# A change to a kernel

A Trainium2 kernel in Tile. Each change is traced through the code before it is run; then its result is given, and at the end why.

## The inputs

From the reference program:

~~~python
D_MODEL = 1024
BATCH = 1
SEQ = 2048
DEPTH = 1
DEC_BATCH = 1
DEC_SEQ = 64
PAST_LEN = 512
CHUNK = 64
D_A = D_MODEL
D_B = D_MODEL
D_MIX = D_A + D_B
CONV_A_W = 3
CONV_B_W = 4
SSM_HEADDIM = 64
SSM_HEADS = D_B // SSM_HEADDIM
SSM_GROUPS = 4
D_STATE = 128
D_XBC = D_B + 2 * SSM_GROUPS * D_STATE
SPLITS = [D_A, D_A, D_A, D_A, D_B, D_XBC, SSM_HEADS]
D_IN_PROJ = sum(SPLITS)
EPS = 1e-5
kernel_name = "hybrid_shortconv_ssd_stream_step"
_first_inputs = setup_inputs
_narrow_inputs = setup_inputs
~~~

The reference program's inputs, by name, type and shape:

~~~text
x_prompt: float32 [1, 2048, 1024]
x_sample: float32 [1, 64, 1024]
state_conv_a: float32 [1, 1, 2, 1024]
state_conv_b: float32 [1, 1, 3, 2048]
state_ssm: float32 [1, 1, 16, 64, 128]
c_prompt: float32 [1, 1024]
c_sample: float32 [1, 1024]
w_mod: float32 [1, 1024, 3072]
b_mod: float32 [1, 3072]
norm_in_w: float32 [1, 1024]
w_in: float32 [1, 1024, 7184]
conv_a_w: float32 [1, 3, 1024]
norm_a_w: float32 [1, 1024]
conv_b_w: float32 [1, 4, 2048]
conv_b_b: float32 [1, 2048]
dt_bias: float32 [1, 16]
a_log: float32 [1, 16]
d_skip: float32 [1, 16]
norm_b_w: float32 [1, 1024]
w_out: float32 [1, 2048, 1024]
norm_f_w: float32 [1024]
~~~

## The kernel

This version passes the check below. Parts that the changes do not touch are left out, as marked.

~~~python
from collections import deque
from contextlib import ExitStack
import concourse.bass as bass
import concourse.tile as tile
from concourse import mybir
from concourse._compat import with_exitstack
F32 = mybir.dt.float32
F32R = mybir.dt.float32r
AF = mybir.ActivationFunctionType
ALU = mybir.AluOpType
D = 1024
NP_TOK = 2048
NS_TOK = 64
NTOK = NP_TOK + NS_TOK
KT = D // 128
NCH = 17
NH = 16
EPS = 1e-5
PASS = ((0, 512, ((0, 512),)), (1024, 544, ((0, 272), (272, 272))))
PRODS = ("A11", "S1", "S2", "S4", "S3", "A12", "A22")
COL_B, COL_C, COL_H, COL_G, COL_Z, COL_X, COL_DT = 0, 1024, 2048, 3072, 4096, 5120, 7168
@with_exitstack
def kernel_body(
# ... lines 24 to 26 left out
    w_mod, b_mod, norm_in_w, w_in, conv_a_w, norm_a_w, conv_b_w, conv_b_b,
    dt_bias, a_log, d_skip, norm_b_w, w_out, norm_f_w, consts,
    y_prompt, y_sample, conv_a_p, conv_b_p, ssm_p, conv_a_s, conv_b_s, ssm_s,
):
    nc = tc.nc
    PE, ACT, DVE, POOL, SP = nc.tensor, nc.scalar, nc.vector, nc.gpsimd, nc.sync
    x_prompt, x_sample = x_prompt[0], x_sample[0]
    w_mod, w_in, w_out = w_mod[0], w_in[0], w_out[0]
    y_prompt, y_sample = y_prompt[0], y_sample[0]
    def tile_rows(ap):
        return ap.rearrange("k (t p) -> (k t) p", p=128)
    def pool(stack, name, bufs=1, **kw):
        return stack.enter_context(tc.tile_pool(name=name, bufs=bufs, **kw))
    dram = pool(ctx, "dram", space=bass.MemoryType.DRAM)
    xb_d = dram.tile([NCH, 128, 2, 8, 128], F32, tag="xb_d", name="xb_d")
    z_d = dram.tile([NCH, 128, 8, 128], F32, tag="z_d", name="z_d")
    va_d = dram.tile([NCH, 128, 8, 128], F32, tag="va_d", name="va_d")
    r_d = dram.tile([NCH * NH, 128], F32, tag="r_d", name="r_d")
    g_d = dram.tile([2, D], F32, tag="g_d", name="g_d")
# ... lines 46 to 51 stand in the diff
    ident, umask = cst[:, 0:128], cst[:, 128:256]
    ones = const.tile([128, 128], F32, tag="ones", name="ones")
    par = const.tile([128, 128], F32, tag="par", name="par")
    ini = const.tile([128, 80], F32, tag="ini", name="ini")
    stash = const.tile([128, 128], F32, tag="stash", name="stash")
    scol = const.tile([128, KT, 2], F32, tag="scol", name="scol")
    bcol = const.tile([128, KT, 2], F32, tag="bcol", name="bcol")
    cvec = const.tile([128, 2, KT], F32, tag="cvec", name="cvec")
    dcol = const.tile([128, 8], F32, tag="dcol", name="dcol")
    dt_t = const.tile([128, NCH, NH], F32, tag="dt_t", name="dt_t")
    acum = const.tile([128, NCH, NH], F32, tag="acum", name="acum")
    dend = const.tile([128, NCH, NH], F32, tag="dend", name="dend")
    cdec = const.tile([128, NCH, NH], F32, tag="cdec", name="cdec")
# ... lines 65 to 80 left out
    def rsqrt_mean(ss, n, out):
        ms = stats.tile([128, 1], F32, tag="ms", name="ms")
        DVE.tensor_scalar(out=ms[:n], in0=ss, scalar1=1.0 / D, scalar2=EPS, op0=ALU.mult, op1=ALU.add)
        POOL.tensor_tensor(out=out, in0=ms[:n], in1=mhalf[:n], op=ALU.pow)
    wo = {}
    def phase_project():
        stack = ExitStack()
        psum = pool(stack, "ps1", bufs=1, space=bass.MemoryType.PSUM, reuse_waits="tile")
        hstack = ExitStack()
        ring = [4, 5, 6, 7]
        def bank(no=None):
            if no is None:
                no = ring.pop(0)
                ring.append(no)
            return psum.tile([128, 512], F32, tag=f"bank{no}", name=f"bank{no}")
        for no in range(8):
            bank(no)
        lp = pool(stack, "lp", bufs=1, reuse_waits="tile")
        top = mix["top"] = pool(ctx, "top", bufs=1, side="right", reuse_waits="tile")
# ... lines 100 to 106 stand in the diff
        def after(fn, tags=(), wait=1):
            later.append((now[0] + wait, frozenset(tags), fn))
        def run_later():
            for _ in range(len(later)):
                item = later.popleft()
                if item[0] <= now[0]:
                    item[2]()
                else:
                    later.append(item)
        def run_bg(credit):
            while bg and credit > 0 and bg[0][0] <= now[0]:
# ... lines 118 to 133 left out
        def row(i, shape, name, dtype=F32):
            flush(i)
            return (top if 2 <= i <= 5 else lp).tile(shape, dtype, tag=f"row{i}", name=name)
        hq = {}
        def h_tile(q, half):
            hq[q] = [home[q].tile([128, 4, half], F32R, tag=f"{kind}{q}", name=f"{kind}{q}") for kind in ("hi", "lo")]
            return hq[q]
        def split(src, hi, lo):
            ACT.copy(out=hi, in_=src)
            DVE.tensor_tensor(out=lo, in0=src, in1=hi.bitcast(F32), op=ALU.subtract)
        home = {}
        for q in ("A22", "A12", "A11"):
            home[q] = hs1
            h_tile(q, 544)
        for i in (0, 1, 6, 7, 2, 3, 5, 4):
            row(i, [128, 1152 if i in (2, 3) else 1094], f"row{i}_")
        for _ in range(2):
            lp.tile([128, 4, 2], F32, tag="ss", name="ss", bufs=2)
            lp.tile([128, 4], F32, tag="ms4", name="ms4", bufs=2)
        lp.tile([128, 2, 4, 2], F32, tag="mcol", name="mcol")
        lp.tile([128, NH], F32, tag="dtb", name="dtb")
        lp.tile([128, NH], F32, tag="alog", name="alog")
        pad(lp, "pad_l", 64)
        pad(top, "pad_t", 192)
        def raw_pair():
            return [top.tile([128, 4, 256], F32, tag=f"raw{i}", name="raw", bufs=2) for i in range(2)]
# ... lines 160 to 162 left out
        def load_rows(chunks, rows):
            out = []
            for i, (c, r) in enumerate(zip(chunks, rows)):
                t = row(r, [128, D], "xt")
                n = 128 if c < 16 else 64
                SP.dma_start(out=t[:n], in_=x_prompt[c * 128:c * 128 + 128, :] if c < 16 else x_sample)
                out.append((i * 128, n, t))
            return out
        def x_sums(xs, ss, i0=0, i1=4):
            for i, (off, n, t) in list(enumerate(xs))[i0:i1]:
                for h in range(2):
                    junk = lp.tile([128, 544], F32, tag="junk", name="junk")
                    ACT.activation(out=junk[:n, 0:512], in_=t[:n, h * 512:(h + 1) * 512], func=AF.Square,
                                   accum_out=ss[:n, i, h:h + 1])
        def x_ss():
            return lp.tile([128, 4, 2], F32, tag="ss", name="ss", bufs=2)
        def x_scale(xs, ss, whole=False):
            w, n = len(xs), xs[0][1]
            ms = lp.tile([128, 4], F32, tag="ms4", name="ms4", bufs=2)
            if not whole:
                DVE.tensor_tensor(out=ms[:n, 0:w], in0=ss[:n, 0:w, 0], in1=ss[:n, 0:w, 1], op=ALU.add)
            DVE.tensor_scalar(out=ms[:n, 0:w], in0=ss[:n, 0:w, 0] if whole else ms[:n, 0:w], scalar1=1.0 / D, scalar2=EPS, op0=ALU.mult, op1=ALU.add)
            POOL.tensor_tensor(out=ms[:n, 0:w], in0=ms[:n, 0:w], in1=mhalf[:n].to_broadcast([n, w]), op=ALU.pow)
            for i, (off, m, t) in enumerate(xs):
                DVE.tensor_scalar(out=t[:m], in0=t[:m], scalar1=ms[:m, i:i + 1], scalar2=None, op0=ALU.mult)
        def turn_x(xs, k):
            pt = bank()
            for off, n, t in xs:
                PE.transpose(pt[:, off:off + n], t[:n, k * 128:(k + 1) * 128], ident[:n, :n])
            return pt
        SRC = ((0, 0), (0, 1), (0, 0), (1, 1), None, (1, 0), (1, 0))
        wstate = {}
        def w_load(g):
            if g >= len(work):
                return
            raw = raw_pair()
            col = work[g][0]
            for i in range(2):
                SP.dma_start(out=raw[i], in_=w_in[512 * i:512 * i + 512, col:col + 256].rearrange("(k p) f -> p k f", p=128))
            wstate[g] = {"raw": raw, "w": {}}
        def quarter(raw, i, j):
            return raw[i][:, :, 128 * j:128 * j + 128]
        def sub(out, a, b):
            DVE.tensor_tensor(out=out, in0=a, in1=b, op=ALU.subtract)
        def w_src(g, j):
            st = wstate[g]
            return st["t3"] if SRC[j] is None else quarter(st["raw"], *SRC[j])
        def w_hi(g, j):
            w = lp.tile([128, 2, 4, 128], F32R, tag=f"w{j}", name=f"w{j}")
            wstate[g]["w"][j] = w
            ACT.copy(out=w[:, 0], in_=w_src(g, j))
        def w_lo(g, j):
            w = wstate[g]["w"][j]
            sub(w[:, 1], w_src(g, j), w[:, 0].bitcast(F32))
            st = wstate[g]
            raw = st["raw"]
# ... lines 219 to 233 left out
        def product(p, g, s):
            q = PRODS[s]
            w = wstate[g]["w"][s]
            hi, lo = hq[q]
# ... lines 238 to 254 left out
        def evac(p, g, s):
            half = PASS[p][1]
# ... lines 257 to 272 left out
        def spill(dst, t, p, gap):
            c0 = 8 * p
# ... lines 275 to 291 left out
        def x_pair(t0):
# ... lines 293 to 303 left out
            def done(p, f):
                t, r = t0 + f, kind["rows"][f]
                n = 1091 if p else 1024
                if t < 8:
                    half, slot = t // 4, t % 4
                else:
                    g = (t - 8) % 4
                    half, slot = g // 2, (4 if t < 12 else 6) + g % 2
                def dst(c0, c1, m):
                    return xb_d[c0:c1, :, half, slot, 0:m].rearrange("c p t -> p c t")
                held = {}
                tags = (2 + f, 4 + f)
                def first():
                    held["acc"] = row(4 + f, [128, 1094], "acc")
                    DVE.tensor_scalar(out=held["acc"][:, 0:n], in0=r[:, 0:n], scalar1=cb_w(0, t), scalar2=None, op0=ALU.mult)
                    if p == 0:
                        POOL.tensor_copy(out=carry_b[:, t, :], in_=r[:, 1024:1027])
                    else:
                        st = stash[:, 0:96].rearrange("p (q s t) -> p q s t", q=2, s=3)
                        POOL.tensor_copy(out=st[:, 0, :, t], in_=r[:, 1024:1027])
                        POOL.tensor_copy(out=st[:, 1, :, t], in_=r[:, 1091:1094])
                    for k in (3, 2, 1):
                        bg.appendleft((0, 1.3, frozenset(tags), lambda k=k: tap(k)))
                def tap(k):
                    acc = held["acc"]
                    DVE.scalar_tensor_tensor(out=acc[:, 0:n], in0=r[:, k:k + n], scalar=cb_w(k, t),
                                             in1=acc[:, 0:n], op0=ALU.mult, op1=ALU.add)
                    if k == 3:
                        after(fin, (4 + f,))
                def fin():
                    acc = held["acc"]
                    ACT.activation(out=acc[:, 0:n], in_=acc[:, 0:n], func=AF.Silu, bias=cb_b(t), scale=1.0)
# ... lines 336 to 339 left out
        def a_pairs(t0):
            held = {}
            def c_begin(p):
                kc["rows"] = held["c"] = [row(f, [128, 1094], "c_row") for f in range(2)]
            def h_begin(p):
                kh["rows"] = []
                for f in range(2):
                    u, t = row(6 + f, [128, 1094], "u_row"), t0 + f
                    kh["rows"].append(u)
                    if p == 0:
                        POOL.memset(u[:, 0:2], 0.0)
                    else:
                        POOL.tensor_copy(out=u[:, 0:2], in_=carry_a[:, t, :])
                        POOL.tensor_copy(out=u[:, 1026:1028], in_=ini[:, 0:16].rearrange("p (s t) -> p s t", t=8)[:, :, t])
            def h_done(p, f):
# ... lines 355 to 360 left out
                def tap(k):
                    if k == 0:
                        DVE.tensor_scalar(out=c[:, 0:n], in0=u[:, 0:n], scalar1=ca_w(0, t), scalar2=None, op0=ALU.mult)
                        if p == 0:
                            POOL.tensor_copy(out=carry_a[:, t, :], in_=u[:, 1024:1026])
                        else:
                            st = stash[:, 96:128].rearrange("p (q s t) -> p q s t", q=2, s=2)
                            POOL.tensor_copy(out=st[:, 0, :, t], in_=u[:, 1024:1026])
                            POOL.tensor_copy(out=st[:, 1, :, t], in_=u[:, 1090:1092])
                        return
                    DVE.scalar_tensor_tensor(out=c[:, 0:n], in0=u[:, k:k + n], scalar=ca_w(k, t),
                                             in1=c[:, 0:n], op0=ALU.mult, op1=ALU.add)
# ... lines 373 to 375 left out
            def gb_begin(kind, name):
                def begin(p):
                    kind["rows"] = [row(6 + f, [128, 1094], name) for f in range(2)]
                    if p:
                        for r in kind["rows"]:
                            POOL.memset(r[:, 1024:1026], 0.0)
# ... lines 382 to 391 left out
            def dst(f):
                def at(c0, c1, m):
                    return va_d[c0:c1, :, t0 + f, 0:m].rearrange("c p t -> p c t")
# ... lines 395 to 401 left out
            def b_last(f):
                c = held["c"][f]
                def part(ps, o, n, sample):
# ... lines 405 to 412 left out
                return part, store
            kc = {"base": 0, "gap": 2, "begin": c_begin, "done": lambda p, f: None}
            kh = {"base": 2, "gap": 2, "begin": h_begin, "done": h_done}
            kg = {"base": 0, "gap": 2, "done": g_done}
            kb = {"base": 0, "gap": 2, "done": b_done, "last": b_last}
            kg["begin"] = gb_begin(kg, "g_row")
            kb["begin"] = gb_begin(kb, "b_row")
            return [(col + t0 * 128, k) for col, k in ((COL_C, kc), (COL_H, kh), (COL_G, kg), (COL_B, kb))]
        def dt_parts():
            held = {}
            nn = NCH * NH
# ... lines 424 to 468 stand in the diff
                da, e, q, sr = (tp[:, i] for i in range(4))
                held["da"] = da
                ACT.activation(out=e, in_=dt_t, func=AF.Abs)
                ACT.activation(out=e, in_=e, func=AF.Exp, scale=-1.0)
                ACT.activation(out=av, in_=av, func=AF.Exp)
                def one():
                    DVE.tensor_scalar(out=q, in0=e, scalar1=2.0, scalar2=None, op0=ALU.add)
                    DVE.reciprocal(out=q, in_=q)
                def two():
                    DVE.tensor_tensor(out=e, in0=e, in1=q, op=ALU.mult)
                    DVE.tensor_tensor(out=q, in0=e, in1=e, op=ALU.mult)
                    DVE.tensor_scalar(out=sr, in0=q, scalar1=2.0 / 15, scalar2=2.0 / 13, op0=ALU.mult, op1=ALU.add)
                def term(m):
                    DVE.tensor_tensor(out=sr, in0=sr, in1=q, op=ALU.mult)
                    DVE.tensor_scalar(out=sr, in0=sr, scalar1=2.0 / m, scalar2=None, op0=ALU.add)
                def end():
                    DVE.tensor_tensor(out=e, in0=e, in1=sr, op=ALU.mult)
                    DVE.scalar_tensor_tensor(out=flat(dt_t), in0=flat(dt_t), scalar=0.0, in1=flat(e), op0=ALU.max, op1=ALU.add)
                    DVE.tensor_scalar(out=av, in0=av, scalar1=-1.0, scalar2=None, op0=ALU.mult)
                    DVE.tensor_tensor(out=da, in0=dt_t, in1=av.unsqueeze(1).to_broadcast([128, NCH, NH]), op=ALU.mult)
# ... lines 489 to 494 left out
            def decays(r):
                flush(r)
                da = flat(held["da"])
                pc, pl = bank(), bank()
                PE.matmul(pc[:, 0:nn], umask, da, start=True, stop=True)
                PE.matmul(pl[:, 0:nn], ones, da, start=True, stop=True)
                DVE.tensor_copy(out=flat(acum), in_=pc[:, 0:nn])
                DVE.tensor_tensor(out=flat(dend), in0=pl[:, 0:nn], in1=flat(acum), op=ALU.subtract)
                ACT.activation(out=flat(dend), in_=flat(dend), func=AF.Exp)
                ACT.activation(out=flat(cdec), in_=pl[:, 0:nn], func=AF.Exp)
            def turn(r):
                pt = bank()
                at = row(r, [128, 3, 128], "acum_t")
                for j, n in enumerate((128, 128, 16)):
                    PE.transpose(pt[:n, j * 128:(j + 1) * 128], flat(acum)[:, j * 128:j * 128 + n], ident)
                DVE.tensor_copy(out=at[:, 0:2, :], in_=pt[:, 0:256].rearrange("p (j t) -> p j t", t=128))
# ... lines 511 to 517 stand in the diff
                gb = gate_held["gb"] = row(4, [128, 256], "gb")
                for j in range(4):
                    SP.dma_start(out=gb[32 * j:32 * j + 2, 0:256], in_=b_mod[:, 2 * D + j * 256:2 * D + (j + 1) * 256]
                                 .partition_broadcast(2).rearrange("p o n -> p (o n)"))
            raw = row(r, [128, D], "raw_gate")
            SP.dma_start(out=raw, in_=w_mod.rearrange("(p k) n -> p k n", k=KT)[:, k, 2 * D:3 * D])
            gate_held[k] = raw
        def gate_part(k):
            raw = gate_held.pop(k)
            if k == 0:
                gate_held["no"] = ring.pop(0)
                gate_held["ps"] = bank(gate_held["no"])
            ps = gate_held["ps"]
            for j in range(4):
                PE.matmul(ps[32 * j:32 * j + 2, 0:256], cvec[:, :, k], raw[:, j * 256:(j + 1) * 256],
                          start=(k == 0), stop=(k == KT - 1))
            if k == KT - 1:
                gb = gate_held["gb"]
                for j in range(4):
                    q, col = slice(32 * j, 32 * j + 2), slice(j * 256, (j + 1) * 256)
                    DVE.tensor_tensor(out=gb[q, 0:256], in0=ps[q, 0:256], in1=gb[q, 0:256], op=ALU.add)
                    SP.dma_start(out=g_d[:, col], in_=gb[q, 0:256])
                ring.append(gate_held["no"])
        def load_state():
            it = gate_held["state"] = row(4, [128, 8, 128], "ssm_in")
            SP.dma_start(out=it, in_=state_ssm[0, 0].rearrange("(t e) q n -> (e q) t n", e=2))
        def turn_state():
            it = gate_held["state"]
            ot = row(5, [128, 8, 128], "ssm_t")
            for hf in range(2):
                pt = bank()
                for j in range(4):
                    PE.transpose(pt[:, j * 128:(j + 1) * 128], it[:, 4 * hf + j, :], ident)
                DVE.tensor_copy(out=ot[:, 4 * hf:4 * hf + 4, :], in_=pt.rearrange("p (j t) -> p j t", t=128))
            SP.dma_start(out=s0_d, in_=ot.rearrange("p j t -> p (j t)"))
        def sample_parts():
            c, n, held = 16, NS_TOK, {}
            sq = stats.tile([128, 2, NS_TOK], F32, tag="sqvah", name="sqs", bufs=1)
            def load(hf):
                v = [row(2 + i, [128, 1024], f"smp{i}") for i in range(4)]
# ... lines 558 to 574 left out
            def decay(hf):
                rb = held["rb"]
                r2 = rb.rearrange("p (j e) t -> p j e t", e=2)
                for e in range(2):
                    q = slice(64 * e, 64 * e + 64)
                    ACT.activation(out=held["et"][q], in_=r2[q, :, e, :], func=AF.Exp)
                for h in range(8):
                    ACT.activation(out=rb[:n, h, :], in_=rb[:n, h, :], func=AF.Relu, scale=-1.0,
                                   bias=acum[:n, c, 8 * hf + h:8 * hf + h + 1])
                ACT.activation(out=rb[:n], in_=rb[:n], func=AF.Exp, scale=-1.0)
            def ssd1(hf):
                xb, lt, bc, xd, xe = (held[k] for k in ("xb", "rb", "bc", "xd", "xe"))
                h0 = 8 * hf
                px, pb = bank(), bank()
                px4 = px.rearrange("p (s t) -> p s t", t=128)
                pb4 = pb.rearrange("p (s t) -> p s t", t=128)
                for g in range(2):
                    PE.matmul(pb4[:n, 2 + g, 0:n], xb[:, 4 + g, :], xb[:, 6 + g, :], start=True, stop=True)
                for g in range(2):
                    PE.transpose(pb4[:n, g, :], xb[:, 4 + g, :], ident)
                for j in range(4):
                    PE.transpose(px4[:n, j, :], xb[:, j, :], ident)
                ACT.copy(out=bc[:n, 0:2, :], in_=pb4[:n, 0:2, :])
                DVE.tensor_tensor(out=bc[:n, 2:4, 0:n], in0=pb4[:n, 2:4, 0:n],
                                  in1=umask[:n, 0:n].unsqueeze(1).to_broadcast([n, 2, n]), op=ALU.mult)
                DVE.tensor_tensor(out=xd[:n], in0=px[:n].rearrange("p (h q) -> p h q", q=64),
                                  in1=dt_t[:n, c, h0:h0 + 8].unsqueeze(2).to_broadcast([n, 8, 64]), op=ALU.mult)
                for g in range(2):
                    DVE.tensor_tensor(out=lt[:n, 4 * g:4 * g + 4, :], in0=lt[:n, 4 * g:4 * g + 4, :],
                                      in1=bc[:n, 2 + g, 0:n].unsqueeze(1).to_broadcast([n, 4, n]), op=ALU.mult)
                DVE.tensor_tensor(out=xe[:n], in0=xd[:n],
                                  in1=dend[:n, c, h0:h0 + 8].unsqueeze(2).to_broadcast([n, 8, 64]), op=ALU.mult)
            def ssd2(hf):
                xb, lt, bc, xd, xe, st = (held[k] for k in ("xb", "rb", "bc", "xd", "xe", "st"))
                py, po, ps = held["p"] = bank(), bank(), bank()
                py4, po4 = (t.rearrange("p (s t) -> p s t", t=128) for t in (py, po))
                for j in range(4):
                    for e in range(2):
                        PE.matmul(py4[64 * e:64 * e + 64, j, 0:n], xd[:n, 2 * j + e, :], lt[:n, 2 * j + e, :],
                                  start=True, stop=True)
                for j in range(4):
                    PE.matmul(po4[:, j, 0:n], st[:, j * 128:(j + 1) * 128], xb[:, 6 + j // 2, :], start=True, stop=True)
                for g in range(2):
                    PE.matmul(ps[:, g * 256:(g + 1) * 256], bc[:n, g, :],
                              xe[:n, 4 * g:4 * g + 4, :].rearrange("p h q -> p (h q)"), start=True, stop=True)
            def join(hf):
# ... lines 621 to 624 left out
                for j in range(4):
                    DVE.scalar_tensor_tensor(out=xb[:, j, :], in0=xb[:, j, :], scalar=dcol[:, 4 * hf + j:4 * hf + j + 1],
                                             in1=py4[:, j, 0:n], op0=ALU.mult, op1=ALU.add)
                DVE.tensor_tensor(out=et, in0=po4[:, :, 0:n], in1=et, op=ALU.mult)
                DVE.tensor_tensor(out=y, in0=y, in1=et, op=ALU.add)
                DVE.tensor_tensor(out=zt, in0=y, in1=zt, op=ALU.mult)
                DVE.tensor_tensor(out=st.rearrange("p (h q) -> p h q", q=64), in0=st.rearrange("p (h q) -> p h q", q=64),
                                  in1=cdec[:, c, h0:h0 + 8].unsqueeze(2).to_broadcast([128, 8, 64]), op=ALU.mult)
                DVE.tensor_tensor(out=st, in0=ps, in1=st, op=ALU.add)
                SP.dma_start(out=vb_d[:, 4 * hf:4 * hf + 4, :], in_=zt)
                ACT.activation(out=et, in_=zt, func=AF.Square)
                DVE.tensor_reduce(out=sq[:, hf, :], in_=et.rearrange("p s t -> p t s"), axis=mybir.AxisListType.X, op=ALU.add)
            def store(hf):
                pt = bank()
                for j in range(4):
                    PE.transpose(pt[:, j * 128:(j + 1) * 128], held["st"][:, j * 128:(j + 1) * 128], ident)
                ACT.copy(out=held["ot"], in_=pt)
                SP.dma_start(out=ssm_s[0, 0].rearrange("(t e) q n -> (e q) t n", e=2)[:, 4 * hf:4 * hf + 4, :],
                             in_=held["ot"].rearrange("p (j t) -> p j t", t=128))
                if hf:
                    pr = bank()
                    for i in range(2):
                        PE.matmul(pr[:n, 0:1], sq[:, i, :], ones[:, 0:1], start=(i == 0), stop=(i == 1))
                    rsqrt_mean(pr[:n, 0:1], n, rbs[:n])
            return load, decay, ssd1, ssd2, join, store
        zs = [z_pair(2 * i) for i in range(4)]
        xs_ = [x_pair(2 * i) for i in range(8)]
        as_ = [a_pairs(2 * i) for i in range(4)]
        mixed = [[], []]
        for g in range(2):
            for i in range(4):
                mixed[0] += [as_[g][i], xs_[4 * g + i]]
                mixed[1] += [xs_[4 * g + i], as_[g][i]]
        tail = as_[2] + as_[3]
        work = [zs[0]] + mixed[0] + tail + zs[1:] + zs + mixed[1] + tail
        NP0 = 28
# ... lines 661 to 676 stand in the diff
        def store_h(t, k0, o, n):
            SP.dma_start(out=hs_d[:, k0:k0 + t.shape[1], o:o + n], in_=t[:, :, 0:n])
        def sample_x():
            xin["s"] = load_rows([16], [2])
            xin["ss"] = x_ss()
            x_sums(xin["s"], xin["ss"])
        def sample_h():
            (off, n, t), = xin["s"]
            pt = bank()
            for k in range(KT):
                PE.transpose(pt[:, k * 64:(k + 1) * 64], t[:n, k * 128:(k + 1) * 128], ident[:n, :n])
            o = row(3, [128, KT, 64], "h_s")
            for k in range(KT):
                ACT.activation(out=o[:, k, :], in_=pt[:, k * 64:(k + 1) * 64], func=AF.Identity,
                               scale=scol[:, k, 1:2], bias=bcol[:, k, 1:2])
            store_h(o, 0, 1024, 64)
        hook(18, 0, sample_x)
        hook(18, 4, lambda: x_scale(xin["s"], xin["ss"]))
        hook(18, 6, sample_h)
# ... lines 696 to 698 left out
        def group_turn(gi, j):
            o = row(4 + j, [128, 4, 256], "h_g")
            for i in range(0, 4, 2):
                pt = bank()
                for e in range(2):
                    k = 4 * j + i + e
                    for off, n, t in xin[gi]:
                        PE.transpose(pt[:, 256 * e + off:256 * e + off + n], t[:n, k * 128:(k + 1) * 128], ident[:n, :n])
                for e in range(2):
                    k = 4 * j + i + e
                    ACT.activation(out=o[:, i + e, :], in_=pt[:, 256 * e:256 * e + 256], func=AF.Identity,
                                   scale=scol[:, k, 0:1], bias=bcol[:, k, 0:1])
            store_h(o, 4 * j, 256 * gi, 256)
        for gi in range(4):
            t0 = 19 * 7 + 1 + 8 * gi
            hook_at(t0, lambda gi=gi: group_load(gi))
            for i in range(2):
                hook_at(t0 + 3 + i, lambda gi=gi, i=i: x_sums(xin[gi], xin[gi, "ss"], i, i + 1))
            hook_at(t0 + 5, lambda gi=gi: x_scale(xin[gi], xin[gi, "ss"]))
            for j in range(2):
                hook_at(t0 + 6 + 2 * j, lambda gi=gi, j=j: group_turn(gi, j))
        blocks = {}
        def sums_in(i):
            for n, (k0, o) in enumerate(((0, 0), (0, 544), (4, 0), (4, 544))):
                t = row(2 + n, [128, 2, 544], "h_q")
                SP.dma_start(out=t, in_=hs_d[:, k0 + 2 * i:k0 + 2 * i + 2, o:o + 544])
                blocks[i, n] = t
        def sums_step(i, n):
            a11, a21, a12, a22 = (blocks[i, x] for x in range(4))
            out, x, y, op = ((a22, a21, a22, ALU.add), (a21, a11, a21, ALU.subtract),
# ... lines 729 to 732 left out
        def behind_at(t, fn):
            behind.setdefault((t // 7, t % 7), []).append(fn)
        for i, (t0, wait) in enumerate(((23 * 7 + 6, 3), (24 * 7 + 6, 5))):
            hook_at(t0, lambda i=i: sums_in(i))
            for n in range(4):
                behind_at(t0 + wait + n, lambda i=i, n=n: sums_step(i, n))
        tm = {}
        SOURCE = {"A11": (hs_d, 0, 0), "A12": (hs_d, 4, 0), "A22": (hs_d, 4, 544),
                  "S1": (hq_d[0], 0, 0), "S3": (hq_d[1], 0, 0), "S2": (hq_d[2], 0, 0), "S4": (hq_d[3], 0, 0)}
        def second_in(j, r):
            src, k0, o = SOURCE[PRODS[j]]
            tm[j] = []
            for i in range(2):
# ... lines 746 to 767 stand in the diff
        sample = sample_parts()
        for hf, at in ((0, 48 * 7), (1, 49 * 7 + 5)):
            for fn, d in zip(sample, (0, 2, 4, 6, 8, 10)):
                hook((at + d) // 7, (at + d) % 7, lambda fn=fn, hf=hf: fn(hf))
        mods = ExitStack()
        mp = pool(mods, "mp", bufs=2, side="right", reuse_waits="tile")
        rows = mp.tile([128, 128], F32, tag="rows", name="rows", bufs=1)
        irow = mp.tile([80, 128], F32, tag="irow", name="irow", bufs=1)
        cpad = mp.tile([128, KT, 32], F32, tag="cpad", name="cpad", bufs=1)
        SP.dma_start(out=cst, in_=consts)
        for s, cv in enumerate((c_prompt, c_sample)):
            SP.dma_start(out=cvec[:, s, :], in_=cv.rearrange("o (p k) -> p (o k)", k=KT))
        def load_piece(g, j):
            t = mp.tile([128, 2, 512], F32, tag="praw", name="praw", bufs=8)
            SP.dma_start(out=t, in_=w_mod.rearrange("(p k) n -> p k n", k=KT)[:, 2 * j:2 * j + 2, g * 512:(g + 1) * 512])
            return t
        def mod_half(half, pieces):
            ps = bank()
            for kk in range(KT):
                for j in range(4):
                    raw = pieces[half + 2 * (j // 2)][kk // 2]
                    PE.matmul(ps[32 * j:32 * j + 32, 0:256], cpad[:, kk, :],
                              raw[:, kk % 2, 256 * (j % 2):256 * (j % 2) + 256], start=(kk == 0), stop=(kk == KT - 1))
            mrow = mp.tile([128, 256], F32, tag="mrow", name="mrow")
            ACT.copy(out=mrow, in_=ps[:, 0:256])
            pm = bank()
            for i in range(2):
                PE.transpose(pm[:, i * 128:(i + 1) * 128], mrow[:, i * 128:(i + 1) * 128], ident)
            m = lp.tile([128, 2, 4, 2], F32, tag="mcol", name="mcol", bufs=1)
# ... lines 797 to 799 left out
            ks = slice(4 * half, 4 * half + 4)
            for a, col in ((0, bcol), (1, scol)):
                bm = ini[:, 64 + 8 * a + 4 * half:68 + 8 * a + 4 * half].unsqueeze(2).to_broadcast([128, 4, 2])
                DVE.tensor_tensor(out=col[:, ks, :], in0=m[:, a], in1=bm, op=ALU.add)
            nin = par[:, 120 + 4 * half:124 + 4 * half].unsqueeze(2).to_broadcast([128, 4, 2])
            DVE.scalar_tensor_tensor(out=scol[:, ks, :], in0=scol[:, ks, :], scalar=1.0, in1=nin, op0=ALU.add, op1=ALU.mult)
# ... lines 806 to 808 left out
        for ap in (conv_a_w[0], norm_a_w, conv_b_w[0], conv_b_b, norm_b_w, norm_in_w):
            n = ap.shape[0] * ap.shape[1] // 128
            small.append((rows[o:o + n, :], tile_rows(ap)))
            o += n
        small.append((irow[0:16, :], tile_rows(state_conv_a[0, 0])))
        small.append((irow[16:64, :], tile_rows(state_conv_b[0, 0])))
        small.append((irow[64:80, :], tile_rows(b_mod)[0:16, :]))
        def load_mods(half):
            for j in range(4):
                for g in (half, half + 2):
                    pieces[g][j] = load_piece(g, j)
                    for _ in range(min(2, len(small))):
                        dst, src = small.pop(0)
                        SP.dma_start(out=dst, in_=src)
        ring[:] = list(range(8))
        POOL.memset(ones, 1.0)
        POOL.memset(mhalf, -0.5)
        POOL.memset(cpad, 0.0)
        stg_stack = ExitStack()
        stg = pool(stg_stack, "stg", bufs=1, reuse_waits="tile")
        stage = {q: stg.tile([128, 4, 512], F32, tag=f"st{q}", name=f"st{q}") for q in ("A11", "A21", "A12", "A22")}
# ... lines 830 to 832 left out
        DVE.tensor_copy(out=cpad[:, :, 0:2], in_=cvec.rearrange("p s k -> p k s"))
        def turn_first(h, ks):
            for k in ks:
                pt = turn_x(first[h], k)
                dst = stage[("A11", "A12", "A21", "A22")[2 * h + k // 4]][:, k % 4, :]
                if k % 2:
                    ACT.copy(out=dst, in_=pt)
                else:
                    DVE.tensor_copy(out=dst, in_=pt)
        pairs_ss = []
        for h, xs in enumerate(first):
            ss = x_ss()
            for i, (off, n, t) in enumerate(xs):
                ACT.activation(out=stage["A22"][:, 2 * (i % 2):2 * (i % 2) + 2, :].rearrange("p k t -> p (k t)"), in_=t,
                               func=AF.Square, accum_out=ss[:, i, 0:1])
            pairs_ss.append(ss)
# ... lines 849 to 854 left out
        pt = bank()
        PE.transpose(pt[:, 0:128], rows, ident)
        PE.transpose(pt[:, 128:208], irow, ident[0:80, 0:80])
        DVE.tensor_copy(out=par, in_=pt[:, 0:128])
        DVE.tensor_copy(out=ini, in_=pt[:, 128:208])
        plain = {g: {} for g in range(2)}
        def plain_w(g, j):
            tag = (j, (4, 5, 6, 3)[j])[g]
            w = plain[g][j] = lp.tile([128, 2, 4, 128], F32R, tag=f"w{tag}", name=f"w{tag}")
            split(quarter(wstate[g]["raw"], j // 2, j % 2), w[:, 0], w[:, 1])
        def block(q, k, eng):
            kk = k + (4 if q in ("A12", "A22") else 0)
            t = stage[q][:, k, :]
            hi, lo = (x[k // 2][:, k % 2, :] for x in rows21) if q == "A21" else (x[:, k, :] for x in hq[q])
            def step():
                if eng is ACT:
                    ACT.activation(out=t, in_=t, func=AF.Identity, scale=scol[:, kk, 0:1], bias=bcol[:, kk, 0:1])
                else:
                    DVE.tensor_scalar(out=t, in0=t, scalar1=scol[:, kk, 0:1], scalar2=bcol[:, kk, 0:1], op0=ALU.mult, op1=ALU.add)
            return step, t, hi, lo
        low = []
        def run(tasks):
            for step, t, hi, lo in tasks:
                if step:
                    step()
                ACT.copy(out=hi, in_=t)
                drain()
                low.append((t, hi, lo))
        def drain():
            while low:
                t, hi, lo = low.pop()
                DVE.tensor_tensor(out=lo, in0=t, in1=hi.bitcast(F32), op=ALU.subtract)
        def plain_product(g, q, j):
            i, f = j // 2, j % 2
            c = 2 * (q in ("A21", "A22")) + f
            if i == 0:
                plain[g]["ps", c] = bank(4 * g + c)
            ps = plain[g]["ps", c]
            w = plain[g][j]
            for k in range(4):
                hi, lo = (x[k // 2][:, k % 2, :] for x in rows21) if q == "A21" else (x[:, k, :] for x in hq[q])
                for n, (a, x) in enumerate(((0, hi), (0, lo), (1, hi))):
                    PE.matmul(ps, w[:, a, k, :], x, start=(i == 0 and k == 0 and n == 0), stop=(i == 1 and k == 3 and n == 2))
        def plain_out(g, q, j):
            c, f = int(q == "A22"), j % 2
            ACT.copy(out=work[g][1]["rows"][f][:, 512 * c:512 * c + 512], in_=plain[g]["ps", 2 * c + f])
        mod_half(0, pieces)
        ring[:] = [4, 5, 6, 7]
# ... lines 903 to 905 left out
        for q in ("A11", "A12", "A22"):
            h_tile(q, 512)
        rows21 = [[row(4 + 2 * n + i, [128, 2, 512], "a21", F32R) for i in range(2)] for n in range(2)]
        plain_w(0, 0)
        run([block("A11", k, DVE) for k in range(4)])
        drain()
        plain_w(0, 1)
        for j in range(2):
            plain_product(0, "A11", j)
        run([block("A21", k, (ACT, DVE)[k % 2]) for k in range(4)])
        drain()
        for j in range(2):
            plain_product(0, "A21", j)
        plain_w(0, 2)
        plain_w(0, 3)
        w_load(2)
        mod_half(1, pieces)
        mods.close()
        for q in ("S1", "S2"):
            home[q] = home.get("S1") or pool(hstack, "hs2", bufs=1, side="right", reuse_waits="tile")
        for q in ("S2", "S1"):
            h_tile(q, 544)
        plain_w(1, 0)
        plain_w(1, 1)
        plain_w(1, 2)
        for j in range(2):
# ... lines 932 to 937 stand in the diff
            t = (S3 if q == "S3" else S)[k // 2][:, k % 2, :]
            a, b, op = {"S1": (stage["A21"][:, k, :], stage["A22"][:, k, :], ALU.add),
                        "S2": (t, stage["A11"][:, k, :], ALU.subtract),
                        "S4": (stage["A12"][:, k, :], t, ALU.subtract),
                        "S3": (stage["A11"][:, k, :], stage["A21"][:, k, :], ALU.subtract)}[q]
            def step():
                DVE.tensor_tensor(out=t, in0=a, in1=b, op=op)
            return step, t
        def sums(q, ks):
            if 0 in ks:
                h_tile(q, 512)
            run([sum_task(q, k) + tuple(x[:, k, :] for x in hq[q]) for k in ks])
# ... lines 950 to 953 left out
        for n, (q, j) in enumerate((("A12", 3), ("A22", 3), ("A12", 2), ("A22", 2))):
            plain_product(0, q, j)
            sums("S1" if n < 2 else "S2", range(2 * (n % 2), 2 * (n % 2) + 2))
# ... lines 957 to 966 left out
        for j in range(2):
            plain_product(1, "A21", j)
# ... lines 969 to 972 left out
        S3 = [row(6 + i, [128, 2, 512], "stS3") for i in range(2)]
# ... lines 974 to 976 left out
        for q in ("S3", "S4"):
            home[q] = home.get("S3") or pool(hstack, "hs3", bufs=1, side="right", reuse_waits="tile")
            h_tile(q, 544)
        for n, (q, j) in enumerate((("A12", 3), ("A22", 3), ("A12", 2), ("A22", 2))):
            plain_product(1, q, j)
            s4, t = (("S4", S), ("S3", S3))[n // 2]
            if n % 2 == 0:
                h_tile(s4, 512)
            run([(None, t[n % 2][:, k, :]) + tuple(x[:, 2 * (n % 2) + k, :] for x in hq[s4]) for k in range(2)])
# ... lines 986 to 990 left out
        def last_w(j):
            raw = wstate[last]["raw"]
            src = quarter(raw, *((0, 0), (0, 1), (1, 0), (1, 1), (1, 0), (1, 1))[j])
            if j >= 4:
                sub(src, src, quarter(raw, 0, j - 4))
            w = wstate[last]["w"][j] = lp.tile([128, 2, 4, 128], F32R, tag=f"w{j}", name=f"w{j}")
            split(src, w[:, 0], w[:, 1])
# ... lines 998 to 1004 left out
        def decay_first(hf):
            for h in range(8):
                ACT.activation(out=fast[hf][:, h, :], in_=fast[hf][:, h, :], func=AF.Relu, scale=-1.0,
                               bias=acum[:, 0, 8 * hf + h:8 * hf + h + 1])
            ACT.activation(out=fast[hf], in_=fast[hf], func=AF.Exp, scale=-1.0)
            held[0, hf] = fast[hf]
        def early_o(k):
            raw_o[k] = row(2 + k, [128, D], "wo_raw")
            SP.dma_start(out=raw_o[k], in_=w_out[k * 128:(k + 1) * 128, :])
        def last_pair():
            w, units = wstate[last]["w"], PASS[1][2]
            pss = {fh: [bank(no) for no in nos] for fh, nos in (((0, 1), (4, 5)), ((1, 1), (6, 7)), ((0, 0), (3, 2)), ((1, 0), (0, 1)))}
            for q, h, js in (("S1", 1, (0, 1)), ("A22", 1, (4, 5)), ("A12", 0, (2, 3)), ("A11", 0, (0, 1))):
                hi, lo = hq[q]
                for f, j in enumerate(js):
                    for u, (o, n) in enumerate(units):
                        for k in range(4):
                            for i, (a, x) in enumerate(((0, hi), (0, lo), (1, hi))):
                                PE.matmul(pss[f, h][u][:, 0:n], w[j][:, a, k, :], x[:, k, o:o + n],
                                          start=(q in ("A12", "S1") and k == 0 and i == 0),
                                          stop=(q in ("A11", "A22") and k == 3 and i == 2))
# ... lines 1026 to 1031 left out
            def load_o(k):
                raw_o[k] = (top if homes[k] == "row4" else lp).tile([128, D], F32, tag=homes[k], name="wo_raw")
                SP.dma_start(out=raw_o[k], in_=w_out[k * 128:(k + 1) * 128, :])
            ends = [as_[3][3][1]["last"](f) for f in range(2)]
            def evac_last(h, sample):
                for f in range(2):
                    for u, (o, n) in enumerate(units):
# ... lines 1039 to 1043 left out
            for k in range(11):
                split_wo(k, raw_o.pop(k))
# ... lines 1046 to 1102 left out
    loads, held, vb_of = {}, {}, {}
    def split_wo(k, raw):
        hi, lo = wo[k]
        nw = na_w(k) if k < 8 else nb_w(k - 8)
        ACT.activation(out=hi, in_=raw, func=AF.Copy, scale=nw)
        DVE.scalar_tensor_tensor(out=lo, in0=raw, scalar=nw, in1=hi.bitcast(F32), op0=ALU.mult, op1=ALU.subtract)
# ... lines 1109 to 1113 left out
        SP.dma_start(out=xb, in_=xb_d[c, :, hf])
        rb = p.tile([128, 8, 128], F32, tag="row4", name="rb")
        SP.dma_start(out=rb, in_=r_d[c * 16 + hf * 8:c * 16 + hf * 8 + 8, :].partition_broadcast(128))
# ... lines 1117 to 1119 left out
        SP.dma_start(out=zt, in_=z_d[c, :, hf * 4:hf * 4 + 4, :])
# ... lines 1121 to 1127 left out
        held[c, hf] = lt
    def phase_mix():
        stack = ExitStack()
        psum = pool(stack, "ps2", bufs=5, space=bass.MemoryType.PSUM, reuse_waits="tile")
        sp = mix["sp"] = pool(stack, "sp", bufs=1, reuse_waits="tile")
        def bank(tag):
            return psum.tile([128, 512], F32, tag=tag, name=tag, bufs=5 if tag == "sd" else 3)
# ... lines 1135 to 1219 left out
        def store_state():
            for hf in range(2):
                ot = sp.tile([128, 4, 128], F32, tag="yt", name="ssm_out", bufs=2)
                pt = bank("sd")
# ... lines 1224 to 1322 left out
        SP.dma_start(out=vb[:, :, 0:n], in_=vb_d)
# ... lines 1324 to 1360 left out
        SP.dma_start(out=gate, in_=g_d[1].partition_broadcast(128))
        SP.dma_start(out=nf, in_=norm_f_w.partition_broadcast(128))
# ... lines 1363 to 1366 left out
        pt = bank("sd")
        PE.transpose(pt[:, 0:128], stash, ident)
        tail = sp.tile([128, 128], F32, tag="yt", name="tail", bufs=2)
        ACT.copy(out=tail, in_=pt[:, 0:128])
        SP.dma_start(out=tile_rows(conv_b_p[0, 0]), in_=tail[0:48, :])
        SP.dma_start(out=tile_rows(conv_b_s[0, 0]), in_=tail[48:96, :])
        SP.dma_start(out=tile_rows(conv_a_p[0, 0]), in_=tail[96:112, :])
        SP.dma_start(out=tile_rows(conv_a_s[0, 0]), in_=tail[112:128, :])
# ... lines 1375 to 1451 left out
def kernel(**inputs):
# ... lines 1453 to 1460 left out
    for name, a in [(n, _np.ascontiguousarray(inputs[n])) for n in _INS] + [("consts", consts)]:
        arrays[f"in_{name}_dram"] = a
        args.append(nc.dram_tensor(f"in_{name}_dram", a.shape, _mybir.dt.from_np(a.dtype), kind="ExternalInput").ap())
    for i, shape in enumerate(_OUTS):
        args.append(nc.dram_tensor(f"out_{i}_dram", shape, _mybir.dt.float32, kind="ExternalOutput").ap())
# ... lines 1466 to 1469 left out
~~~

## The check

Each version is built for the chip and then run in the instruction-level simulator with its race detector on. The run must end, and the outputs must be finite and agree with the reference within bounds. A version can fail by a data race, a semaphore race, a deadlock, NaN or inf, wrong values, a read of memory that it has not written, or a refusal by the build. The simulator fills memory that was never written with NaN and refuses most reads of bytes that still belong to an earlier tile. Tile gives a tile its slot at its first write; tiles of one tag take their slots in the order in which the code first writes them, while other ready work may be reordered; a deadlock over slots is found when the kernel is built. The race detector takes semaphore waits and drains, with what follows from them, as order. Queue order serves between TensorE's matmuls and transposes, except in the row-tile case below; on another engine it does not order a compute instruction's write after an earlier compute instruction's read, whatever the distance. It also counts as data races, when nothing orders them, two engines on one PSUM bank and 32-partition quadrant, reads included; two matmuls from different row tiles of one tiling mode into one bank and quadrant; and two Pool instructions in which different Q7 cores both read or both write the same 16 partitions, the cores being counted from each operand's start partition. A wait on an engine's compute instruction covers its earlier compute instructions. Most reads of SBUF or PSUM bytes last written under another tensor's name are refused, padding included.

## Change 1, to the kernel above

~~~diff
--- before.py
+++ after.py
@@ -46,6 +46,7 @@
     vb_d = dram.tile([128, 8, NS_TOK], F32, tag="vb_d", name="vb_d")
     s0_d = dram.tile([128, D], F32, tag="s0_d", name="s0_d")
     hs_d = dram.tile([128, KT, 1088], F32, tag="hs_d", name="hs_d")
+    h0_d = dram.tile([128, KT, 1024], F32, tag="h0_d", name="h0_d")
     hq_d = dram.tile([4, 128, 4, 544], F32, tag="hq_d", name="hq_d")
     const = pool(ctx, "const")
     cst = const.tile([128, 256], F32, tag="cst", name="cst")
@@ -100,7 +101,7 @@
         hs1 = pool(hstack, "hs1", bufs=1, side="right", reuse_waits="tile")
         carry_b = lp.tile([128, 16, 3], F32, tag="carry_b", name="carry_b")
         carry_a = lp.tile([128, 8, 2], F32, tag="carry_a", name="carry_a")
-        wdt = lp.tile([128, 12, 48], F32R, tag="wdt", name="wdt")
+        wdt = lp.tile([128, KT, 32], F32, tag="wdt", name="wdt")
         bg, later, now = deque(), deque(), [0]
         def push(cost, fn, tags=(), ready=0):
             bg.append((ready, cost, frozenset(tags), fn))
@@ -424,45 +425,41 @@
             def flat(t):
                 return t.rearrange("p c h -> p (c h)")
             def load():
-                held["raw"] = raw = lp.tile([128, 12, NH], F32, tag="dt_raw", name="dt_raw")
-                SP.dma_start(out=raw[:, 0:8, :], in_=w_in[:, COL_DT:COL_DT + NH].rearrange("(k p) f -> p k f", p=128))
-                POOL.memset(wdt[:, :, 32:48].bitcast(F32), 0.0)
+                POOL.memset(wdt[:, :, NH:32], 0.0)
+                SP.dma_start(out=wdt[:, :, 0:NH], in_=w_in[:, COL_DT:COL_DT + NH].rearrange("(k p) f -> p k f", p=128))
                 held["bias"] = lp.tile([128, NH], F32, tag="dtb", name="dtb", bufs=1)
                 held["av"] = lp.tile([128, NH], F32, tag="alog", name="alog", bufs=1)
                 SP.dma_start(out=held["bias"], in_=dt_bias.partition_broadcast(128).rearrange("p o h -> p (o h)"))
                 SP.dma_start(out=held["av"], in_=a_log.partition_broadcast(128).rearrange("p o h -> p (o h)"))
-            def split_dt():
-                raw = held["raw"]
-                sub(raw[:, 8:12, :], raw[:, 4:8, :], raw[:, 0:4, :])
-                ACT.copy(out=wdt[:, :, 16:32], in_=raw)
-                sub(wdt[:, :, 0:16], raw, wdt[:, :, 16:32].bitcast(F32))
-            def project_dt(p, r):
-                half = PASS[p][1]
-                dtT = held["dtT"] = row(r, [32, 1088], "dtT")
-                for h2, (qa, qb, kb0) in enumerate((("A11", "A12", 4), ("S1", "A22", 8))):
-                    for o, n in PASS[p][2]:
-                        ps = bank()
-                        for i, (q, k0) in enumerate(((qa, 0), (qb, kb0))):
-                            hi, lo = hq[q]
-                            for k in range(4):
-                                PE.matmul(ps[0:32, 0:n], wdt[:, k0 + k, 0:32], hi[:, k, o:o + n], start=(i == 0 and k == 0), stop=False)
-                                PE.matmul(ps[0:32, 0:n], wdt[:, k0 + k, 16:48], lo[:, k, o:o + n], start=False, stop=(i == 1 and k == 3))
-                        ACT.copy(out=dtT[:, h2 * half + o:h2 * half + o + n], in_=ps[0:32, 0:n])
+            def fetch(p, k, r):
+                t = held[p, k] = row(r, [128, 1024 + 64 * p], "h_dt")
+                SP.dma_start(out=t, in_=(hs_d if p else h0_d)[:, k, :])
+            def project_dt(p, k):
+                if k == 0:
+                    held["no"] = ring.pop(0)
+                    held["ps"] = bank(held["no"])
+                t = held.pop((p, k))
+                for j in range(4):
+                    o, n = 256 * j, 320 if p and j == 3 else 256
+                    PE.matmul(held["ps"][32 * j:32 * j + 32, 0:n], wdt[:, k, :], t[:, o:o + n], start=(k == 0), stop=(k == KT - 1))
+            def take_dt(p, r):
+                held["dtT"] = dtT = row(r, [128, 320], "dtT")
+                ACT.copy(out=dtT[:, 0:256], in_=held["ps"][:, 0:256])
+                if p:
+                    ACT.copy(out=dtT[96:128, 256:320], in_=held["ps"][96:128, 256:320])
+                ring.append(held["no"])
             def gather(p):
                 dtT, bias = held["dtT"], held["bias"]
                 pt = bank()
-                v = pt[:, 0:288].rearrange("p (c w) -> p c w", w=32)
-                for c in range(8 + p):
-                    n = 128 if c < 8 else 64
-                    PE.transpose(v[:n, c, :], dtT[:, c * 128:c * 128 + n], ident[0:32, 0:32])
                 if p:
                     DVE.memset(dt_t[:, 16, :], 0.0)
-                for c0, c1, n in ((0, 8, 128), (8, 8 + p, 64)):
-                    if c1 > c0:
-                        o = dt_t[:n, 8 * p + c0:8 * p + c1, :]
-                        DVE.tensor_tensor(out=o, in0=v[:n, c0:c1, 0:16],
-                                          in1=bias[:n].unsqueeze(1).to_broadcast([n, c1 - c0, NH]), op=ALU.add)
-                        DVE.tensor_tensor(out=o, in0=v[:n, c0:c1, 16:32], in1=o, op=ALU.add)
+                for i in range(2 + p):
+                    q, n = (slice(0, 128), 128) if i < 2 else (slice(96, 128), 64)
+                    v = pt[:n, i * 128:i * 128 + q.stop - q.start]
+                    PE.transpose(v, dtT[q, i * 128:i * 128 + n], ident[q, q])
+                    v = v.rearrange("p (j w) -> p j w", w=32)[:, :, 0:NH]
+                    o = dt_t[:, 8 * p + i:8 * p + 8:2, :] if i < 2 else dt_t[:n, 16:17, :]
+                    DVE.tensor_tensor(out=o, in0=v, in1=bias[:n].unsqueeze(1).to_broadcast([n, o.shape[1], NH]), op=ALU.add)
             def softplus(r):
                 av = held["av"]
                 tp = held["tp"] = row(r, [128, 4, NCH, NH], "dt_tmp")
@@ -511,7 +508,7 @@
                 DVE.tensor_copy(out=at[0:16, 2, :], in_=pt[0:16, 256:384])
                 SP.dma_start(out=r_d[0:256, :].rearrange("(j p) t -> p j t", p=128), in_=at[:, 0:2, :])
                 SP.dma_start(out=r_d[256:272, :], in_=at[0:16, 2, :])
-            return load, split_dt, project_dt, gather, softplus, decays, turn
+            return load, fetch, project_dt, take_dt, gather, softplus, decays, turn
         gate_held = {}
         def gate_load(k, r):
             if k == 0:
@@ -661,16 +658,13 @@
         hooks = {}
         def hook(g, s, fn):
             hooks.setdefault((g, s), []).append(fn)
-        dt_load, dt_split, dt_project, dt_gather, dt_softplus, dt_decays, dt_turn = dt_parts()
+        dt_load, dt_fetch, dt_project, dt_take, dt_gather, dt_softplus, dt_decays, dt_turn = dt_parts()
         def hook_at(t, fn):
             hook(t // 7, t % 7, fn)
         for k in range(8):
             hook_at(51 * 7 + 3 + 2 * k, lambda k=k: gate_load(k, 2 + k % 2))
             hook_at(51 * 7 + 6 + 2 * k, lambda k=k: gate_part(k))
         hook(16, 3, dt_load)
-        hook(17, 0, dt_split)
-        hook(18, 3, lambda: dt_project(0, 5))
-        hook(18, 5, lambda: dt_gather(0))
         hook(18, 6, load_state)
         hook(19, 3, turn_state)
         xin = {}
@@ -746,22 +740,29 @@
                 t = row(r + i, [128, 2, 544], "t_q")
                 SP.dma_start(out=t, in_=src[:, k0 + 2 * i:k0 + 2 * i + 2, o:o + 544])
                 tm[j].append(t)
-        def second(j):
-            hi, lo = h_tile(PRODS[j], 544)
-            for i, t in enumerate(tm.pop(j)):
-                split(t, hi[:, 2 * i:2 * i + 2, :], lo[:, 2 * i:2 * i + 2, :])
+        def second(j, part=(0, 1)):
+            hi, lo = h_tile(PRODS[j], 544) if part[0] == 0 else hq[PRODS[j]]
+            for i in part:
+                split(tm[j][i], hi[:, 2 * i:2 * i + 2, :], lo[:, 2 * i:2 * i + 2, :])
             if j + 3 < 7:
                 second_in(j + 3, (6, 2, 4)[j % 3])
         hook(26, 0, lambda: second_in(0, 6))
         hook(26, 1, lambda: second_in(1, 2))
         hook(26, 2, lambda: second_in(2, 4))
-        for j, t in enumerate((1, 2, 4, 5, 6, 7, 9)):
+        for j, t in enumerate((1, 2, 4, 5, 6, 7)):
             behind_at(27 * 7 + t, lambda j=j: second(j))
-        hook(30, 0, lambda: dt_project(1, 2))
-        hook(30, 2, lambda: dt_gather(1))
-        hook(30, 4, lambda: dt_softplus(3))
-        hook(31, 2, lambda: dt_decays(3))
-        hook(31, 4, lambda: dt_turn(4))
+        for i in range(2):
+            behind_at(27 * 7 + 8 + i, lambda i=i: second(6, (i,)))
+        for i in range(16):
+            p, k = divmod(i, KT)
+            hook_at(28 * 7 + 3 + i, lambda p=p, k=k, i=i: dt_fetch(p, k, 4 + i % 4))
+            hook_at(28 * 7 + 5 + i, lambda p=p, k=k: dt_project(p, k))
+            if k == KT - 1:
+                hook_at(28 * 7 + 5 + i, lambda p=p: dt_take(p, 2))
+                hook_at(28 * 7 + 6 + i, lambda p=p: dt_gather(p))
+        hook(31, 1, lambda: dt_softplus(3))
+        hook(32, 0, lambda: dt_decays(3))
+        hook(32, 1, lambda: dt_turn(4))
         hook_at(54 * 7, lambda: load_first(0))
         for k in range(4):
             hook_at(54 * 7 + 1 + k // 2, lambda k=k: early_o(k))
@@ -932,6 +933,9 @@
             plain_product(1, "A11", j)
         run([block(q, k, (ACT, DVE)[k % 2]) for q in ("A12", "A22") for k in range(4)])
         drain()
+        for n, q in enumerate(("A11", "A12", "A21", "A22")):
+            k0, o = 4 * (n % 2), 512 * (n // 2)
+            SP.dma_start(out=h0_d[:, k0:k0 + 4, o:o + 512], in_=stage[q])
         work[0][1]["begin"](0)
         S = [row(2 + i, [128, 2, 512], "stS") for i in range(2)]
         def sum_task(q, k):
~~~

### Trace

1. Hunks in order.
- DRAM pool: new tile `h0_d` [128, 8, 1024].
- `wdt`: F32R [128, 12, 48] becomes F32 [128, 8, 32].
- `dt_parts`: `load` memsets and DMAs `wdt` directly. `split_dt` is removed. New `fetch` fills a row tile from `hs_d` or `h0_d`. `project_dt` runs one k per call into one held ring bank. New `take_dt` fills `dtT` [128, 320]. `gather` has new transposes and a strided `dt_t` write.
- The return tuple and its unpacking grow by one.
- Hooks (17,0), (18,3), (18,5) are removed.
- `second` gains `part`, and j=6 is split into two calls.
- The dt schedule moves to ticks 199 to 217 on rows 4 to 7 and row 2. `softplus`, `decays` and `turn` move later.
- Four DMAs from `stage[q]` into `h0_d`.

2. Contents of `h0_d`. n=0: A11, k0=0, o=0. n=1: A12, k0=4, o=0. n=2: A21, k0=0, o=512. n=3: A22, k0=4, o=512. `turn_first` writes `stage[(...)[2 * h + k // 4]]`, so h picks the token half and k//4 the K half, which matches. Together the four cover all 8 × 1024 columns. Is the data modulated and unspoiled? `step` in `block` rewrites `t` in place for A11 and A21 earlier and for A12 and A22 on the line just above. `sum_task` writes `t` in `S`/`S3` and only reads `stage`. The DMAs therefore store plain modulated h.

3. `wdt` writers. `POOL.memset(wdt[:, :, NH:32], 0.0)` and the SP DMA into `0:NH` are disjoint and together fill 32 columns at (16,3), long before the first read at tick 201. Source and destination are both F32, so the SP queue performs no cast. Each descriptor run is 16 elements. The tile shrinks from 2304 to 1024 bytes per partition and `dt_raw` goes, so SBUF use falls.

4. `hs_d` reads for p=1. `sample_h` writes columns 1024:1088 for all k. `group_turn` writes 256·gi for gi 0 to 3 and k 0 to 7, at t0+6 and t0+8 with t0 = 134, 142, 150, 158, so the last write is at tick 166. All 1088 columns are written under that name before tick 207. The fetch tile is [128, 1088], within the 1094 of rows 4 to 7. `sums_step` works on row tiles and `SOURCE` takes the sums from `hq_d`; the store lines 729 to 732 are left out.

5. Fetch and project by hand. i=0: fetch at 199 into row 4, project at 201. i=1: 200, row 5, 202. i=4: fetch at 203 into row 4 again, whose last tile was read at 201. i=7: 206, row 7, 208. i=15: 214, row 7, 216. Each dt tile lives for two ticks and its slot returns after four.

6. Do other users of rows 4 to 7 cross these lifetimes? `mixed[0]` is 16 pairs, `tail` 8, so NP0 = 1+16+8+3 = 28, and groups 28 to 31 are the four `zs` of pass 1. The first x pair is group 32, tick 224. `second_in(6, 6)` comes from `second(3)` and holds rows 6 and 7 until `second(6,(0,))` at 197 and `second(6,(1,))` at 198. The dt fetches reach rows 6 and 7 at 201 and 202, after both. Rows 4 and 5 hold `tm[5]`, consumed at 196, ahead of 199. The body of `z_pair` is left out; `plain_out` and `S` on rows 2 and 3 sit beside `work[0]` rows, and `kc` takes rows 0 and 1.

7. The split `second`. Part (0,) calls `h_tile`, and part (1,) reuses `hq["A22"]`. `j + 3 < 7` is false for j=6, so no load is doubled. For j<6 the default (0,1) repeats the old loop, and `tm[j]` is set fresh by `second_in`. A22 is product s=6 of group 28, tick 202, later than 198.

8. PSUM accumulation in `project_dt`. Four groups share one bank at partitions 0, 32, 64 and 96, each with `start=(k == 0)`. The Trainium skill, "PSUM — Partial Sum Buffer", states that a first matmul clears bits only in the quadrants it writes and that groups in different quadrants of a bank are independent, which closes it. Contraction is 128 partitions, so these are column tiles, not row tiles. Widths are 256, or 320 for p=1, j=3: columns 768:1088, inside tile and bank. Both operands are F32. `ring.pop(0)` keeps `bank()` off this bank while it is held.

9. Ring handover. At tick 208 the hooks run in registration order: `project(0,7)`, `take(0)`, then `fetch` for i=9. At 209: `gather(0)` (registered at i=7), then `project(1,0)`, then the fetch for i=10. `take(0)` has copied `held["ps"]` and returned the bank before `project(1,0)` replaces it. Three ring banks remain during each hold, and `gather` needs one.

10. `take_dt` reads. All 128 partitions × 256 columns were written by the four matmuls, 16 of each 32 rows being products with zeros. For p=1 `[96:128, 256:320]` was written by j=3. `dtT` for p=1 takes row 2 at 216, after `gather(0)` read the earlier tile at 209. `softplus` takes row 3 at (31,1) = 218, after `gather(1)` at 217.

11. `gather` layout. `dtT[32j+h, col]` is token 256j+col. For i<2 the transpose of columns 128i:128i+128 gives `v[t, 32j+h]`, token 256j+128i+t, chunk 2j+i. `dt_t[:, 8p+i:8p+8:2, :]` lists chunks 8p+i+2j, shape [128, 4, 16], equal to `v[:, :, 0:NH]`. For i=2: `dtT[96:128, 256:320]` is tokens 768+256=1024 onward, the sample; `v` is [64, 32], reshaped [64, 1, 16], into chunk 16. The memset covers rows 64 to 127 of chunk 16. Only written parts of `dtT` and `pt` are read. Each add has one PSUM input and one SBUF input from partition 0.

12. The i=2 transpose is a 32-row tile at partition 96, with `ident[96:128, 96:128]` starting at the same partition and output at PSUM partition 0. The Trainium skill, "TensorE: Matmul & The Clock Gate", allows positions 0/32/64/96 when they match the operands' start partitions, and they do. Does it race the earlier full-height transposes in bank `pt`? Order in the loop is transpose 1, DVE add 1, transpose 2. Tile serializes a same-bank pair of two engines within one tensor, so add 1 waits on transpose 1 and transpose 2 waits on add 1. A wait on transpose 1 covers transpose 0. Later TensorE writes to that bank belong to a new tile, reused after the DVE add that follows transpose 2.

13. Removed waits and later consumers. `split_dt` fed only the old matmuls. `decays` at 224 and `turn` at 225 precede the sample part at 48·7. The five or more queued `softplus` steps are in left-out lines; `flush(r)` opens `decays`. Row 4 at 225 falls at the start of an x pair, whose `acc` is taken through `row(4 + f)` after its products.

14. No certain fault appears. Precision moves from a three-term F32R split to plain F32. The riskiest new access is the row-96 transpose into a bank already written by full-height transposes, ordered through the preceding `DVE.tensor_tensor(out=o, in0=v, ...)`. Next come a slot conflict with left-out `z_pair` rows and a build refusal of the partition-96 operand. The forecast is a pass.

Verdict before the run: it passes the check (chance of passing: 70 in 100).

### Result

The version passed the check. It also gave the right result on a Trainium2 chip.

## Why change 1 passed

A near version read memory that it had not written, or went out of bounds:

~~~text
RuntimeError: Attempt to read data for psum tensor bank5_4996 (id: 133) accessed memory that's potentially conflicting with
  - bank5_4077 (line 96, id: 110)
~~~

From that version to this one:

~~~diff
--- before.py
+++ after.py
@@ -102,5 +102,5 @@
         carry_b = lp.tile([128, 16, 3], F32, tag="carry_b", name="carry_b")
         carry_a = lp.tile([128, 8, 2], F32, tag="carry_a", name="carry_a")
-        wdt = lp.tile([128, KT, NH], F32, tag="wdt", name="wdt")
+        wdt = lp.tile([128, KT, 32], F32, tag="wdt", name="wdt")
         bg, later, now = deque(), deque(), [0]
         def push(cost, fn, tags=(), ready=0):
@@ -426,5 +426,6 @@
                 return t.rearrange("p c h -> p (c h)")
             def load():
-                SP.dma_start(out=wdt, in_=w_in[:, COL_DT:COL_DT + NH].rearrange("(k p) f -> p k f", p=128))
+                POOL.memset(wdt[:, :, NH:32], 0.0)
+                SP.dma_start(out=wdt[:, :, 0:NH], in_=w_in[:, COL_DT:COL_DT + NH].rearrange("(k p) f -> p k f", p=128))
                 held["bias"] = lp.tile([128, NH], F32, tag="dtb", name="dtb", bufs=1)
                 held["av"] = lp.tile([128, NH], F32, tag="alog", name="alog", bufs=1)
@@ -441,9 +442,10 @@
                 for j in range(4):
                     o, n = 256 * j, 320 if p and j == 3 else 256
-                    PE.matmul(held["ps"][32 * j:32 * j + NH, 0:n], wdt[:, k, :], t[:, o:o + n], start=(k == 0), stop=(k == KT - 1))
+                    PE.matmul(held["ps"][32 * j:32 * j + 32, 0:n], wdt[:, k, :], t[:, o:o + n], start=(k == 0), stop=(k == KT - 1))
             def take_dt(p, r):
                 held["dtT"] = dtT = row(r, [128, 320], "dtT")
-                n = 256 + 64 * p
-                ACT.copy(out=dtT[:, 0:n], in_=held["ps"][:, 0:n])
+                ACT.copy(out=dtT[:, 0:256], in_=held["ps"][:, 0:256])
+                if p:
+                    ACT.copy(out=dtT[96:128, 256:320], in_=held["ps"][96:128, 256:320])
                 ring.append(held["no"])
             def gather(p):
@@ -452,11 +454,10 @@
                 if p:
                     DVE.memset(dt_t[:, 16, :], 0.0)
-                for i, n in ((0, 128), (1, 128), (2, 64))[0:2 + p]:
-                    PE.transpose(pt[:n, i * 128:(i + 1) * 128], dtT[:, i * 128:i * 128 + n], ident)
-                    v = pt[:n, i * 128:(i + 1) * 128].rearrange("p (j w) -> p j w", w=32)[:, :, 0:NH]
-                    if i < 2:
-                        o = dt_t[:, 8 * p + i:8 * p + 8:2, :]
-                    else:
-                        o, v = dt_t[:n, 16:17, :], v[:, 3:4, :]
+                for i in range(2 + p):
+                    q, n = (slice(0, 128), 128) if i < 2 else (slice(96, 128), 64)
+                    v = pt[:n, i * 128:i * 128 + q.stop - q.start]
+                    PE.transpose(v, dtT[q, i * 128:i * 128 + n], ident[q, q])
+                    v = v.rearrange("p (j w) -> p j w", w=32)[:, :, 0:NH]
+                    o = dt_t[:, 8 * p + i:8 * p + 8:2, :] if i < 2 else dt_t[:n, 16:17, :]
                     DVE.tensor_tensor(out=o, in0=v, in1=bias[:n].unsqueeze(1).to_broadcast([n, o.shape[1], NH]), op=ALU.add)
             def softplus(r):
~~~

The most fragile place was the read of the dt accumulator in `take_dt`. The rule comes from the check and the message: most reads of bytes that still belong to an earlier tile are refused, padding included. Here `wdt` is 32 columns wide, `POOL.memset(wdt[:, :, NH:32], 0.0)` fills the upper 16, and each matmul writes `held["ps"][32 * j:32 * j + 32, 0:n]`. Four j cover all 128 partitions over columns 0:256, which is exactly what `ACT.copy(out=dtT[:, 0:256], ...)` reads. Columns 256:320 are written only by j=3 at p=1, and the second copy and the i=2 transpose keep to `96:128`.

The near version wrote `32 * j:32 * j + NH`, 16 of each 32 partitions, then copied `held["ps"][:, 0:n]` over all 128. The other 64 partitions still belonged to the bank's earlier tile, which fits `bank5_4996` conflicting with `bank5_4077`. The message names no instruction; the copy at p=0 is likely the first such read. At p=1 it would also have read columns 256:320 of partitions 0 to 95 (not run).

On a chip that stale data would have entered full-height transposes, with the padding columns dropped by `[:, :, 0:NH]`; whether that harms the result was not run. This version was right on the chip.

The trace in hindsight. The forecast was right. Step 10 decided it, with step 3 supplying the zero columns and step 11 the narrowed transpose. Step 14 ranked the row-96 transpose as riskiest; the near run shows the full-height PSUM copy was the proven hazard. The result settles the partition-96 operand: it builds, passes the race detector and ran right on the chip. It also settles row conflicts with `z_pair` and plain F32 precision. Steps 4, 6 and 13 rested on left-out lines: the `sums_step` stores, the `z_pair` rows and the `softplus` queueing. Step 7's "tick 202" for A22 and step 9's three remaining banks also assumed the left-out main loop.

To carry over. When matmuls are packed into one PSUM bank by quadrant and one copy evacuates it, check the copy's partitions and columns against what each matmul wrote under that tile. Outputs narrower than 32 partitions, or one quadrant wider than the rest, leave gaps.
